# A change to a kernel

A Trainium2 kernel in raw Bass. Each change is traced through the code before it is run; then its result is given, and at the end why.

## The inputs

From the reference program:

~~~python
D_MODEL = 1024
BATCH = 1
SEQ = 512
DEPTH = 1
MEM_LEN = 256
A_HEADS = 8
A_HEAD_DIM = 64
A_WIDTH = A_HEADS * A_HEAD_DIM
MOBA_BLOCK = 256
MOBA_TOPK = 3
Q_BLOCK = 128
G_HEADS = 4
G_WIDTH = D_MODEL - A_WIDTH
G_HEAD_V = G_WIDTH // G_HEADS
G_KEY_WIDTH = G_WIDTH // 2
G_HEAD_K = G_KEY_WIDTH // G_HEADS
G_GATE_RANK = 16
G_GATE_NORM = 16.0
G_CHUNK = 64
MIX_WIDTH = A_WIDTH + G_WIDTH
IN_SPLITS = (A_WIDTH, A_WIDTH, A_WIDTH, G_KEY_WIDTH, G_KEY_WIDTH, G_WIDTH, G_GATE_RANK, G_WIDTH)
IN_COLS = 3 * A_WIDTH + 2 * G_KEY_WIDTH + G_WIDTH + G_GATE_RANK + G_WIDTH
X_HEADS = 4
X_HEAD_DIM = D_MODEL // X_HEADS
D_FF = 4 * D_MODEL
RP_BUCKETS = 32
RP_MAX_DIST = 128
EPS = 1e-6
GMLP_WIDTH = 512
GMLP_GROUPS = 4
GMLP_GROUP_DIM = GMLP_WIDTH // GMLP_GROUPS
CHUNK = 128
ATTN_PATTERNS = ((128, 1), (512, 4), (2048, 16))
N_ATTN_GROUPS = len(ATTN_PATTERNS)
HEADS_PER_GROUP = 4
HEAD_DIM = 128
ATTN_GROUP_WIDTH = HEADS_PER_GROUP * HEAD_DIM
ROPE_DIM = HEAD_DIM // 4
def setup_inputs(seed=0):
    out = dict(first_inputs(seed))
    for name, value in second_inputs(seed + 1).items():
        if name != "x":
            out[name + "_2"] = value
    return out
def setup_inputs(seed=0):
    import zlib
    import numpy as np
    out = dict(_drawn_inputs(seed))
    spreads = {}
    factors = {'norm_xattn': 8.0,
     'norm_mem': 6.001,
     'b_gate_2': 8.0,
     'ln_v_bias_2': 5.854,
     'norm_mlp': 3.855}
    for name, (base, spread) in spreads.items():
        noise = np.random.default_rng([zlib.crc32(name.encode()), seed]).standard_normal(out[name].shape)
        drawn = base * np.exp(spread * noise) if base else spread * noise
        out[name] = __import__('jax').numpy.asarray(drawn.astype(out[name].dtype))
    for name, factor in factors.items():
        out[name] = (out[name] * factor).astype(out[name].dtype)
    return out
~~~

## The kernel

This version passes the check below. Parts that the changes do not touch are left out, as marked.

~~~python
import math
from contextlib import ExitStack
from itertools import chain
import numpy as np
import concourse.bass as bass
from concourse import mybir
F32 = mybir.dt.float32
F32R = mybir.dt.float32r
I32 = mybir.dt.int32
ACT = mybir.ActivationFunctionType
ALU = mybir.AluOpType
AX = mybir.AxisListType
P = 128
T = 512
TT = T // P
D = 1024
KC = D // P
M = 256
MT = M // P
A_HEADS, A_DIM = 8, 64
G_HEADS, G_DK, G_DV, G_RANK = 4, 64, 128, 16
G_NORM = 16.0
X_HEADS, X_DIM = 4, 256
FF = 4096
# ... lines 25 to 27 left out
RADIUS = 64
# ... lines 29 to 33 left out
LEVELS = (64, 32, 16, 8, 4, 2, 1)
# ... lines 35 to 44 left out
NCOLS = _at
# ... lines 46 to 50 left out
def stream_groups():
# ... lines 52 to 60 left out
    for p in range(PATTERNS):
        out += [("w_in_2", 0, D, 1024 + (PATTERNS * n + p) * width, 512) for n in range(3)]
    out += [("w_in_2", 0, D, 512 * n, 512) for n in (1, 0)]
    out += [("w_in_2", 0, D, 1024 + 3 * PATTERNS * width + 512 * n, 512) for n in range(4)]
    out += [("w_branch_a_2", 0, 512, 0, D), ("w_branch_b_2", 0, 512, 0, D)]
    out += [("w_out_2", 0, D, 512 * n, 512) for n in range(2)]
    out += mlp("w_up_2", "w_down_2")
    return out
GROUPS = stream_groups()
# ... lines 70 to 76 stand in the diff
    def __init__(self, n, slot, source, load):
        self.n, self.slot, self.source, self.load = n, slot, source, load
class Step:
# ... lines 80 to 86 stand in the diff
        self.rows, self.half, self.bank, self.blk, self.mid = rows, half, bank, blk, mid
        self.first, self.splits = first, splits
        self.ready, self.qk_ready, self.after = ready, qk_ready, after
        self.tiles, self.gains, self.chunks, self.row, self.row_n = tiles, gains, chunks, row, row_n
        self.of = of
        self.fused = fused
        self.units, self.tiles_free, self.held = units, tiles_free, held
        self.roped, self.packed, self.rstd, self.xn, self.hi, self.xrows, self.smax, self.merged = (
            roped, packed, rstd, xn, hi, xrows, smax, merged)
# ... lines 96 to 101 stand in the diff
class Schedule:
    def __init__(self):
        self.items, self.body, self.open = [], None, []
        self.fills, self.counts = [0] * 8, {}
# ... lines 106 to 109 left out
        self.mine, self.coming = [], [self.unit(("first", t)) for t in range(4)]
# ... lines 111 to 121 left out
    def count(self, name, n):
        c = [self.counts.get(name, 0), 0]
        self.counts[name] = c[0] + n
        if self.body is not None:
            self.open.append((c, ("count", name)))
        return c
    def add(self, kind, banks=(), counts=(), **more):
        fields = dict(more)
        for name, n in dict(counts).items():
            fields[name] = self.count(name, n)
        st = Step(kind, list(banks), [self.fill(b) for b in banks], **fields)
        (self.items if self.body is None else self.body).append(st)
        return st
# ... lines 135 to 147 left out
    def units_of(self, g):
        out, first = [], self.n_units
# ... lines 150 to 177 left out
        elif kind in UNITS:
# ... lines 179 to 182 left out
        self.before = (list(self.fills), dict(self.counts), self.group, self.n_units, self.n_raw, self.n_down)
        self.again = [u.slot for u in self.coming]
    def end_loop(self):
        fills, counts, group, n_units, n_raw, n_down = self.before
# ... lines 187 to 212 left out
    def gemm(self, *args, **more):
        for _ in self.bank_steps(*args, **more):
            pass
    def bank_steps(self, out, major, src, rows=KC, banks=4, halves=1, ready=None, blk=0, mid=None, dst=None, p=None,
             after=None, fused=False, pairs=False, by_tile=False, halved=None, of=None, in_parts=False, banks_at=None):
# ... lines 218 to 224 left out
        steps = halves * banks
        free = [] if g == 0 else [(b, self.fills_of(b)) for b in ((3, 5) if pairs else (self.last_bank,))]
        for i in range(steps):
# ... lines 228 to 231 left out
            splits_lo = None
            if by_tile:
                self.early_free = free
                splits = [self.split_of(u, free) for u in (self.coming[0:2] if i == 0 else [])]
                splits_lo = splits[0:1]
            elif out == "mix" and blk == 1:
                self.early_free = free
                splits = [self.split_of(u, free) for u in (self.coming[0:2] if i == 0 else [])]
            elif in_parts:
                self.early_free, splits = free, []
            elif halved:
                splits = [self.split_of(u, free) for u in (self.coming if i == 0 else [])]
            elif out == "kx":
                self.early_free, splits = free, []
            elif out == "va":
                self.early_free = free
                splits = [self.split_of(u, free) for u in (self.coming[i:i + 1] if i < 2 else [])]
            elif pairs:
                at_step = {0: self.coming[0:4], 2: self.coming[4:6], 3: self.coming[6:7]}.get(i, [])
                when = [("tile", self.count("tile_done", 0), (2 if i == 3 else 0) + j) for j in range(2)]
                splits = [self.split_of(u, free if i == 0 else [when[j]]) for j, u in enumerate(at_step)]
            else:
                at_step = [u for j, u in enumerate(self.coming) if (0 if fused else j * steps // 4) == i]
                splits = [self.split_of(u, free) for u in at_step]
            counts = {"up": {"sq": 1}, "mix": {"yg": 1}, "merge": {"hi": 1, "merged": 1}, "rope": {"packed": 1}, "vx": {"hi": 1}}.get(out, {})
            together_at = (i % 2 == 1) if pairs else i == steps - 1
            halves_ready = halved if i == steps - 1 else None
            st = self.add("gemm", [bank], counts, out=out, major=major, src=src, rows=rows, half=half,
                          first=(b == 0), splits=splits, splits_lo=splits_lo, units=[self.placed(u) for u in self.mine],
                          ready=ready if i == (1 if pairs else steps - 1 if fused else 0) else None, bank=bank, nth=b, halved=halves_ready, blk=blk, mid=mid, dst=dst, p=p,
                          after=after, part=self.count("lo_a", 0))
# ... lines 263 to 269 left out
            elif fused or pairs:
# ... lines 271 to 275 left out
                if pairs and i == 3:
                    st.tiles_free = (0, 1, 2)
                    self.count("tile_done", 3)
            if i == steps - 1:
                self.last_bank = bank
            yield st
    def ahead(self, steps):
        out, self.items = self.items, []
        for _ in steps:
# ... lines 285 to 291 stand in the diff
        self.coming = self.units_of(g + 1)
        if self.body is not None and self.group == self.before[2] + 4:
            for u, slot in zip(self.coming, self.again):
                u.slot = slot
# ... lines 296 to 303 stand in the diff
            splits = []
            for u in self.coming:
                after = place.get(u.slot, -1)
# ... lines 307 to 313 stand in the diff
    value, growth = count
    if turn is None or growth == 0:
        return value + plus
    assert value + plus > 0
    return turn * growth + (value + plus)
# ... lines 319 to 327 left out
def make_schedule():
# ... lines 329 to 331 left out
    def go(steps, n):
        for _ in range(n):
            next(steps, None)
# ... lines 335 to 339 left out
        st = s.add("scale", counts={"rstd": 1, "xn": 1}, src=src, n=tt)
# ... lines 341 to 345 left out
    def transposed(tiles, gains, dst, src, of=None):
        chunks = [4, 5, 6, 7, 0, 1, 2, 3] if src == "mix" else list(range(KC))
        st = s.add("turn", range(KC), {"hi": KC}, tiles=tiles, gains=gains, dst=dst, src=src, chunks=chunks,
                   ready=all_out() if src == "mix" else None, of=of)
        return [(chunks.index(c), st.fill[chunks.index(c)], 1) for c in range(KC)]
    def norm(gain, dst, tiles=TT, of=None):
        return transposed(tiles, [gain] * KC, dst, s.scaled, of)
    def square(mode, tt, half, st, row_n):
        made = s.count(("xg_first", "xg_last")[half], 1)
        s.gained[mode, tt] = made[0]
        sq = s.add("square", counts={"sq_sum": 1}, mode=mode, n=tt, half=half, row_n=row_n, made=made, ready=[(st.bank, st.fill[0], 1)])
# ... lines 357 to 361 left out
    def moments(mode, tt, yg=None):
        st = s.add("moments", (), {"rstd": 1}, mode=mode, n=tt, yg=yg, mean=s.added["mix" if mode == "mix" else (mode, tt)])
        s.rstd_at[mode, tt] = st.rstd[0]
    def apply(mode, tt):
        counts = {"final": {"xn": 1}, "mix": {"xrows": 2}, "last": {}}[mode]
        from_psum = mode == "mix"
        st = s.add("apply", (), counts, mode=mode, n=tt, rstd=[s.rstd_at[mode, tt], 0],
                   made=None if from_psum else [s.gained[mode, tt], 0], ready=s.gained[mode, tt] if from_psum else None)
        s.applied[tt] = st.xrows
        s.scaled_at[tt] = st.xn
    def again(tt):
        made = [s.counts.get("sq_sum", 0), 0]
        guard(("again", tt), ("sq_sum", made), (tt, tt + 1), EPS)
        st = s.add("again", (), {"rstd": 1, "sq_sum": 2}, n=tt, xrows=s.applied[tt], mean=s.added["again", tt])
        s.rstd_at["again", tt] = st.rstd[0]
    def gain(tt):
        st = s.add("gain", (), {"xn": 2}, n=tt, rstd=[s.rstd_at["again", tt], 0])
# ... lines 379 to 381 left out
        st = s.add("turn2", (b, b + 1), mode=mode, n=tt, xn=s.scaled_at[tt])
        s.turned[tt] = st
        return filled_by(st)
    def turned(tt, sides=(0, 1), lowered_too=True):
# ... lines 386 to 389 left out
    def lowered(tt, sides=(0, 1)):
        for g in sides:
            s.add("lowered", n=tt, half=g, of=s.turned[tt], made=s.turned[tt, g].hi)
    def tile_by_tile(steps, work):
        for tt in range(TT):
            go(steps, 1)
            work(tt)
    def ready():
        return [(b, s.fills_of(b), 0) for b in range(4)]
    def all_out():
        return [(b, s.fills_of(b), 0) for b in range(8)]
# ... lines 401 to 408 stand in the diff
        sums = s.count("sum_a", 4)
        s.add("parts", held=s.count("lo_a", 7), sum_a=sums, sq=s.count("sq", 0), dst=dst)
        up()
        down(first=True)
        up()
        down()
        s.begin_loop((CHUNKS - 4) // 2)
        for _ in range(2):
# ... lines 417 to 430 stand in the diff
    s.add("start", n=0, splits=[s.split_of(u, []) for u in s.coming[0:1]])
    act_ready = norm("norm_mix", "act", of="opening")
    s.add("start", n=1, splits=[s.split_of(u, []) for u in s.coming[1:4]])
    s.gemm("glaqk", "T", "act", ready=act_ready, fused=True)
# ... lines 435 to 437 left out
    steps = s.bank_steps("vg", "tok", "act")
# ... lines 439 to 441 left out
    last = len(LEVELS)
    s.levels = {last: s.add("level", SIDE, n=last, qk_ready=qk_ready)}
    go(steps, 4)
    steps = chain(s.bank_steps("rg", "tok", "act"), s.bank_steps("qa", "T", "act"), s.bank_steps("ka", "T", "act"),
                  s.bank_steps("va", "tok", "act", banks_at=(0, 1, 2, 0)))
# ... lines 447 to 458 left out
    for tt in range(MT):
# ... lines 460 to 473 left out
        st = s.add("mem_turn", banks, {"hi": len(chunks)}, chunks=chunks, xn=s.scaled)
# ... lines 475 to 485 left out
    steps = chain(s.bank_steps("kx", "T", "memT", ready=mem_ready, blk=0, banks_at=(0, 1, 0, 1)),
                  s.bank_steps("kx", "T", "memT", blk=1, banks_at=(0, 1, 0, 1)),
                  s.bank_steps("vx", "tok", "memT", banks=2, blk=0), s.bank_steps("vx", "tok", "memT", banks=2, blk=1))
    for p in range(1, A_HEADS // 2):
# ... lines 490 to 502 left out
        else:
            go(steps, 1)
            first = s.items.pop()
# ... lines 506 to 517 left out
    st = s.add("og_turn", (4, 5, 6, 7), {"hi": 4})
# ... lines 519 to 525 left out
    steps = s.bank_steps("qx", "T", "act", ready=act_ready, blk=0)
# ... lines 527 to 530 left out
    steps = s.bank_steps("qx", "T", "act", blk=1)
# ... lines 532 to 541 left out
    xo = s.ahead(s.bank_steps("add", "tok", "mid", dst="x", blk=0, in_parts=True))
# ... lines 543 to 557 left out
    tile_by_tile(s.bank_steps("add", "tok", "mid", dst="x", blk=1), lambda tt: scale("x", tt, "evac"))
# ... lines 559 to 561 left out
    roped = [None]
    def project(p, halved=None, of=None):
        for dst in ("q", "k"):
            yield from s.bank_steps("rope", "T", "act", halved=halved if dst == "q" else None, of=of, dst=dst, p=p, after=roped[0])
            roped[0] = s.add("rope", counts={"roped": 1, "packed": 0}, dst=dst, p=p).roped
    def first_end(steps):
        turned_at = [None] * TT
        for tt in range(TT):
# ... lines 570 to 585 left out
        of = []
        s.add("half", of=of, ready=turned_at[0] + turned_at[1], banks_of=(0, 3))
        lowered(2)
        apply("final", 3)
        turned_at[3] = turn2("final", 3)
        turned(3)
        s.add("half", of=of, ready=[], banks_of=(3, 4))
        s.add("row2", counts={"rstd": 1, "xrows": TT}, made=[s.gained["final", 0], 0])
# ... lines 594 to 600 stand in the diff
        v_ready, mine = ready(), roped[0]
        qk_banks = lambda h: (4, 5) if p == 0 else (4 + h % 2,)
        t_banks = (4, 5) if p == 0 else (6,)
        steps = project(p + 1) if p + 1 < PATTERNS else s.bank_steps("v", "tok", "act")
        qk = s.add("bt_qk", qk_banks(0), {"smax": 1}, h=0, p=p, roped=mine)
        for h in range(B_HEADS):
            go(steps, 1)
            t = s.add("bt_t", t_banks, h=h, p=p, ready=filled_by(qk))
# ... lines 609 to 628 left out
    steps = s.bank_steps("gate", "T", "act", blk=0)
    go(steps, 4)
    s.add("ybsum", ready=attended)
    steps = s.bank_steps("gate", "T", "act", blk=1)
# ... lines 633 to 645 left out
    first = list(s.bank_steps("mix", "tok", "act", ready=merged_ready, blk=0))
    guard("mix", ("sq_mix", first[-1].yg), (4, 8), EPS)
    steps, turned_at = s.bank_steps("mix", "tok", "act", blk=1), []
    for tt in range(TT):
        st = next(steps)
# ... lines 651 to 666 left out
    of = []
# ... lines 668 to 671 left out
    s.add("park", ready=all_out()[4:])
    s.gemm("up", "T", "act", pairs=True, halved=turned_at[2] + turned_at[3], of=of)
    def second_end(steps):
        for tt in range(TT):
            square("last", tt, 0, next(steps), 5)
            if tt >= 1:
                apply("last", tt - 1)
            square("last", tt, 1, next(steps), 5)
# ... lines 680 to 686 stand in the diff
    with ExitStack() as ctx:
        def sem(name):
            return ctx.enter_context(nc.semaphore(name))
        slab_bytes = 212800 + 8 * 1024
        base = -(-nc.sbuf_base // 64) * 64
        ctx.enter_context(nc.sbuf_tensor("slab", [P, slab_bytes], mybir.dt.uint8, align_bytes=64))
        top = [0]
        KB = 1024
        region = {}
# ... lines 696 to 707 left out
        act_hi = place("act_hi", "act", [KC, T], F32R)
        act_lo = place("act_lo", "act", [KC, T], F32R, 16 * KB)
# ... lines 710 to 713 left out
        def const(name, shape, dtype=F32, rows=P):
            n = int(np.prod(shape)) * 4
            t = nc.alloc_sbuf_tensor_at(name, [rows] + shape, dtype, offset=base + region["const"] + cat[0])
# ... lines 717 to 720 left out
        cols = const("cols", [NCOLS])
# ... lines 722 to 725 left out
        rstd = const("rstd", [16])
        phase = cat[0]
# ... lines 728 to 734 left out
        nmax = const("nmax", [A_HEADS, TT])
# ... lines 736 to 791 left out
        sq = place("sq", "v", [4, T])
        s1, s2, s3, s4 = (place(name, "u", [2, 2 * P], skip=2 * n * KB) for n, name in enumerate(("s1", "s2", "s3", "s4")))
        a_hi = place("a_hi", "mid", [7, 2, 2 * P], F32R)
        a_lo = place("a_lo", "mid", [7, 2, 2 * P], F32R, 14 * KB)
        t2 = place("t2", "mid", [WORDS], skip=28 * KB)
# ... lines 797 to 802 stand in the diff
        sums = {dst: place(f"sums_{dst}", where, [4, 2, 512]) for dst, where in (("x", "y"), ("y", "x"))}
        sums_of = {dst: {f"q{n}": sums[dst][:, k] for k, n in enumerate((1, 6, 5, 7))} for dst in "xy"}
        slot = lambda name, n, shape, skip=0: place(name, *(("y", shape, F32, 8 * KB * n + skip) if n < 2 else
# ... lines 806 to 826 left out
        psum = ctx.enter_context(nc.psum_tensor("banks", [P, 8, 512], F32))
# ... lines 828 to 830 left out
        x_dram = nc.dram_tensor("x_dram", [P, TT * D], F32).ap()
# ... lines 832 to 836 left out
        hi_w = sem("hi_w")
        lo_w = sem("lo_w")
        hi_made = sem("hi_made")
# ... lines 840 to 846 stand in the diff
        xn_made = sem("xn_made")
        x_rows = sem("x_rows")
        x_in = [sem(f"x_in{tt}") for tt in range(TT)]
# ... lines 850 to 858 left out
        smax, shares_made, row_scored = sem("smax"), sem("shares_made"), sem("row_scored")
# ... lines 860 to 863 left out
        packed, roped = sem("packed"), sem("roped")
# ... lines 865 to 871 left out
        merged = sem("merged")
        stored = sem("stored")
# ... lines 874 to 877 left out
        sq_mix, sq_sum, mean_made = sem("sq_mix"), sem("sq_sum"), sem("mean_made")
# ... lines 879 to 896 left out
        def wait_ready(eng, ready, turn):
            for b, count, plus in ready:
                wait(eng, bank_free[b], at(count, turn, plus))
# ... lines 900 to 918 left out
        def block_sums(eng, st, turn):
            eng.wait_ge(sq_made, at(st.sq, turn))
            wait(eng, lo_a, at(st.held, turn))
            eng.tensor_tensor(s1[:], sq[:, 0:2, low_], sq[:, 2:4, low_], ALU.add).then_inc(sum_a, 1)
            eng.wait_ge(sum_a, at(st.sum_a, turn, 1))
            eng.tensor_tensor(s3[:], sq[:, 0:2, top_], sq[:, 0:2, low_], ALU.subtract).then_inc(sum_a, 1)
            eng.tensor_tensor(s2[:], s1[:], sq[:, 0:2, top_], ALU.subtract).then_inc(sum_a, 1)
            eng.wait_ge(sum_a, at(st.sum_a, turn, 3))
            eng.tensor_tensor(s4[:], sq[:, 2:4, top_], s2[:], ALU.subtract).then_inc(sum_a, 1)
# ... lines 928 to 933 stand in the diff
            if st.out == "kx":
                return kx[:, 4 * st.blk + b, :], psum[:, st.bank, 0:M], 1.0, b in (1, 2)
# ... lines 936 to 954 left out
        def _(sp):
            for tt in range(TT):
                sp.dma_start(x[:, tt, :], a["x"][P * tt:P * tt + P, :]).then_inc(x_in[tt], 16)
# ... lines 958 to 962 left out
            def load(kind, slot, tile, free, turn):
# ... lines 964 to 968 left out
                else:
                    sp.dma_start(w_down[:, slot, :], src).then_inc(down_in[slot], 16)
            n = 0
            while n < len(s.loads):
# ... lines 973 to 984 left out
                if s.loads[n][0] == "raw" and turns > 2:
                    with sp.Fori(0, turns) as turn:
# ... lines 987 to 991 left out
                    n += 1
            for tt in range(TT):
# ... lines 994 to 1000 stand in the diff
            def product(out_ap, lhs, rhs, start, stop):
                pe.matmul(out_ap, lhs[0], rhs[0], start=start, stop=False)
# ... lines 1003 to 1008 left out
            def begin(bank, count, turn):
                wait(pe, bank_free[bank], at(count, turn))
            def gemm(st, turn):
                if st.fused is None:
                    return
                if st.halved is not None:
                    half_of(st.fused, 1, st.halved, turn)
                    return
                if not st.fused:
                    begin(st.bank, st.fill[0], turn)
                if st.after == "yb" and st.half == 0 and st.bank == 0:
                    pe.wait_ge(yb_split, 1)
                for k in range(st.rows):
                    tile = k // 2 + st.half * (st.rows // 2)
                    if (st.first or st.fused) and k % 2 == 0:
                        pe.wait_ge(lo_w, at(st.units[tile][0], turn, 1))
                    if st.rows == 4 and st.out == "add" and st.first and st.half == 0 and k == 0:
                        pe.wait_ge(lo_a, at(st.part, turn))
                    if st.ready is not None:
                        wait_ready(pe, st.ready[k:k + 1], turn)
                    for one in st.fused or (st,):
                        if st.fused and k == 0:
                            begin(one.bank, one.fill[0], turn)
                        mm = contract(one, k, tile)
                        if k == st.rows - 1:
                            mm.then_inc(bank_done[one.bank], 1)
                    if k % 2 == 1 and tile in st.tiles_free:
                        mm.then_inc(tile_done, 1)
# ... lines 1037 to 1087 left out
            def handle(st, turn):
# ... lines 1089 to 1093 left out
                elif k == "half":
                    first, end = st.banks_of
# ... lines 1096 to 1325 left out
                elif k == "bt_pv":
# ... lines 1327 to 1330 left out
                    if st.p == 0:
                        lower, upper = (psum[:, b, :] for b in st.banks)
                        low, up = slice(0, RADIUS), slice(RADIUS, P)
# ... lines 1334 to 1359 left out
        def _(act):
            step = [0]
            def then(ins):
                step[0] += 1
                ins.then_inc(act_step, 1)
                act.wait_ge(act_step, step[0])
# ... lines 1366 to 1386 left out
            def gemm(st, turn):
# ... lines 1388 to 1437 left out
                elif st.out == "merge":
                    act.wait_ge(merged, at(st.merged, turn, 1))
                    act.activation(act_hi[:, 4 * st.half + b, :], gate[st.half][:, b, :], ACT.Copy).then_inc(hi_made, 1)
            def handle(st, turn):
                k = st.kind
                if k == "start":
                    split(st, turn)
                    if st.n == 1:
                        act.wait_ge(glr_in, 16)
                        act.wait_ge(pad_made, 2)
                        act.activation(g_both[:, :, 0:G_RANK], g_raw[:], ACT.Copy).then_inc(glr_hi, 1)
                        act.activation(g_both[:, :, 2 * G_RANK:3 * G_RANK], g_raw[:], ACT.Copy).then_inc(glr_hi, 1)
                elif k == "gemm":
# ... lines 1451 to 1456 stand in the diff
                            b, count = st.of[j]
                            act.wait_ge(bank_done[b], at(count, turn))
                            part_hi(st, j, turn)
# ... lines 1460 to 1470 stand in the diff
                    act.wait_ge(sq_made, at(st.sq, turn))
                    for j in range(7):
# ... lines 1473 to 1488 left out
                elif k == "square":
                    tt, part = st.n, slice(512 * st.half, 512 * st.half + 512)
                    halves = [sumsq[:, 4 + tt:5 + tt], sumsq[:, 8 + tt:9 + tt]]
# ... lines 1492 to 1501 left out
                elif k == "moments":
# ... lines 1503 to 1507 left out
                    first = one(sumsq, 4)
                    if st.mode == "final":
                        first = one(sumsq, 12)
# ... lines 1511 to 1516 left out
                elif k == "again":
                    tt = st.n
                    halves = [sumsq[:, tt:tt + 1], sumsq[:, 12 + tt:13 + tt]]
# ... lines 1520 to 1555 left out
                elif k == "farprep":
                    act.wait_ge(cum_made, 2)
                    then(act.activation(q_far[:], cum[:], ACT.Exp, scale=1.0 / G_NORM))
                    last = cum[:].rearrange("q c (t n) -> q c t n", t=TT)[:, :, :, P - 1]
# ... lines 1560 to 1645 left out
                elif k == "lnv":
# ... lines 1647 to 1649 left out
                    act.activation(rstd[:, 0:TT], lnv[:, 0:TT], ACT.Exp, scale=-0.5).then_inc(rstd_made, 1)
                elif k == "ya":
                    act.wait_ge(merged, at(st.merged, turn, 1))
                    act.activation(mid_hi[0][:, st.n, :], ya_sum[:, st.n % 2, :], ACT.Copy).then_inc(hi_made, 1)
                elif k == "ybsplit":
                    act.wait_ge(yb_sum, 1)
                    wait_ready(act, st.ready, turn)
                    act.activation(mid_hi[1][:], u_b[0][:], ACT.Copy).then_inc(hi_made, 1)
# ... lines 1658 to 1661 left out
        def _(dve):
            step = [0]
            def then(ins):
                step[0] += 1
                ins.then_inc(dve_step, 1)
                dve.wait_ge(dve_step, step[0])
            def split(st, turn):
                for n, slot, kind, raw, load, free in st.splits_lo:
                    split_waits(dve, free, turn)
# ... lines 1671 to 1698 stand in the diff
                if plain is not None and not plain[3]:
                    filled()
                    dve.tensor_scalar(plain[0], plain[1], plain[2], None, ALU.mult).then_inc(bank_free[b], 1)
                elif st.out == "vx":
                    part = slice(512 * st.blk, 512 * st.blk + 512)
                    dve.wait_ge(hi_made, at(st.hi, turn, 1))
                    dve.tensor_tensor(vx_lo[:, b, part], psum[:, b, :], vx_hi[:, b, part], ALU.subtract).then_inc(bank_free[b], 1)
                elif st.out == "rg":
                    dve.wait_ge(sig_made, b + 1)
                    dve.tensor_tensor(sg[:, b, :], psum[:, b, :], sg[:, b, :], ALU.mult).then_inc(bank_free[b], 1)
                elif st.out == "add":
# ... lines 1710 to 1712 left out
                    if st.after == "x_back":
                        dve.wait_ge(x_back[st.nth], 16)
                    part = dst[:, st.nth, col0:col0 + 512]
                    dve.tensor_tensor(part, psum[:, b, :], part, ALU.add).then_inc(bank_free[b], 1)
                elif st.out == "up":
                    dve.wait_ge(bank_free[b], at(st.fill[0], turn, 1))
                    dve.tensor_tensor(sq[:, b, :], sq[:, b, :], sq[:, b, :], ALU.mult).then_inc(sq_made, 1)
# ... lines 1720 to 1724 left out
                elif st.out == "mix":
                    dve.wait_ge(row_in, 16 * 4)
                    dve.wait_ge(sq_mix, at(st.yg, turn, 1))
                    cols_of = slice(512 * st.blk, 512 * st.blk + 512)
                    dve.tensor_tensor(h_tok[:, st.nth, cols_of], psum[:, b, :], row[:, cols_of], ALU.mult).then_inc(bank_free[b], 1)
                elif st.out == "bra":
                    filled()
                    g = gate[st.half][:, b, :]
                    dve.tensor_tensor(g, psum[:, b, :], g, ALU.mult).then_inc(bank_free[b], 1)
                elif st.out == "merge":
# ... lines 1735 to 1737 left out
                    dve.tensor_tensor(ga, ga, gb, ALU.add).then_inc(merged, 1)
                    split(st, turn)
                    if (st.half, b) == (1, TT - 1):
                        dve.wait_ge(hi_made, at(st.hi, turn, 1))
                        dve.tensor_tensor(act_lo[:, 4 + b, :], ga, act_hi[:, 4 + b, :], ALU.subtract).then_inc(bank_free[b], 1)
            def handle(st, turn):
                k = st.kind
                if k == "start":
                    split(st, turn)
                    if st.n == 1:
                        dve.wait_ge(glr_hi, 2)
                        for n in range(2):
                            hi, lo = (slice(k * G_RANK, k * G_RANK + G_RANK) for k in (2 * n, 2 * n + 1))
                            dve.tensor_tensor(g_both[:, :, lo], g_raw[:], g_both[:, :, hi], ALU.subtract).then_inc(glr_lo, 1)
                elif k == "gemm":
# ... lines 1753 to 1758 stand in the diff
                        dve.wait_ge(bank_done[b], at(st.fill[t], turn, 1))
                        kept = INTO[st.n] in sums_of[st.dst]
                        if kept:
                            part = sums_of[st.dst][INTO[st.n]][:, t, :]
                        else:
                            rows, cols = INTO[st.n]
                            part = dst[:, 2 * rows + t, 512 * cols:512 * cols + 512]
                        if st.first and (kept or st.dst == "y"):
# ... lines 1767 to 1770 left out
                elif k == "parts":
# ... lines 1772 to 1774 left out
                    if st.dst == "y":
                        dve.wait_ge(parked, 16)
                elif k == "scale":
                    src, dst = (mem, memn) if st.src == "mem" else (x, y)
                    tt = st.n
                    dve.wait_ge(rstd_made, at(st.rstd, turn, 1))
                    dve.tensor_scalar(dst[:, tt, :], src[:, tt, :], rstd[:, tt:tt + 1], None, ALU.mult).then_inc(xn_made, 1)
                elif k == "square" and st.half == 1:
# ... lines 1783 to 1785 left out
                    dve.tensor_tensor(gained[st.mode][:, st.n, 512:D], src[:, st.n, 512:D], row[:, 512:D], ALU.mult).then_inc(xg_last, 1)
                    dve.wait_ge(xg_last, at(st.made, turn, 1))
                elif k == "apply":
                    tt, xg = st.n, gained[st.mode]
                    r = rstd[:, tt:tt + 1]
                    dve.wait_ge(rstd_made, at(st.rstd, turn, 1))
                    if st.mode == "mix":
                        wait_ready(dve, st.ready, turn)
                    else:
                        dve.wait_ge(xg_first, at(st.made, turn, 1))
                    if st.mode == "final":
                        dve.wait_ge(row2_in, 16)
                        dve.scalar_tensor_tensor(h_tok[:, tt, :], xg[:, tt, :], r, row2[:], ALU.mult, ALU.mult).then_inc(xn_made, 1)
                    elif st.mode == "mix":
                        dve.wait_ge(x_rows, TT)
                        for half in range(2):
                            part = slice(512 * half, 512 * half + 512)
                            dve.scalar_tensor_tensor(x[:, tt, part], xg[:, tt, part], r, x[:, tt, part], ALU.mult, ALU.add
                                                     ).then_inc(x_rows, 1)
                        dve.wait_ge(x_rows, at(st.xrows, turn, 2))
                    else:
# ... lines 1807 to 1813 stand in the diff
                    dve.wait_ge({"sq_sum": sq_sum, "sq_mix": sq_mix}[signal], at(count, turn, 1))
                    mean = sumsq[:, st.chunks[0]:st.chunks[1]]
                    dve.tensor_scalar(mean, mean, st.half, None, ALU.add).then_inc(mean_made, 1)
                elif k == "gain":
                    tt = st.n
                    dve.wait_ge(rstd_made, at(st.rstd, turn, 1))
# ... lines 1820 to 1824 left out
                elif k == "lowered":
                    g = st.half
                    b = st.of.banks[g]
                    dve.wait_ge(hi_made, at(st.made, turn, 1))
# ... lines 1829 to 1831 left out
                elif k == "turn":
                    dve.wait_ge(cols_in, 16)
                    for n_c, c in enumerate(st.chunks):
                        b, n = n_c, P * st.tiles
                        dve.wait_ge(hi_made, at(st.hi, turn, n_c + 1))
# ... lines 1837 to 1861 left out
                elif k == "level":
                    dve.wait_ge(own_clear, 1)
                    dve.wait_ge(const_in, 32)
                    if st.n < len(LEVELS):
                        size = LEVELS[st.n]
                        halves = lambda ap: ap.rearrange("q n (b s l) -> q n b s l", s=2, l=size)[:, :, :, 1, :]
# ... lines 1868 to 2085 left out
        def _(pool):
# ... lines 2087 to 2097 left out
            def handle(st, turn):
                k = st.kind
                if k == "tsum":
                    if st.ready is not None:
                        wait_ready(pool, st.ready, turn)
                    first = [4 * c for c in st.held]
# ... lines 2104 to 2106 left out
                    pool.tensor_tensor(t1[:], w_down[:, 1, :], w_down[:, 0, :], ALU.subtract).then_inc(sum_w, 1)
                    pool.wait_ge(down_in[3], at(landed_at, turn, 16))
                    pool.wait_ge(sum_w, at(first, turn, 1))
                    pool.tensor_tensor(t2[:], w_down[:, 3, :], t1[:], ALU.subtract).then_inc(sum_w, 1)
                    pool.tensor_tensor(w_down[:, 1, :], w_down[:, 3, :], w_down[:, 1, :], ALU.subtract).then_inc(sum_w, 1)
                    pool.wait_ge(down_in[2], at(landed_at, turn, 16))
                    pool.wait_ge(sum_w, at(first, turn, 2))
# ... lines 2114 to 2131 stand in the diff
                        pool.wait_ge(hi_made, at(st.hi, turn, 1))
                        pool.tensor_tensor(act_lo[:, 4 * st.half + b, :], gate[st.half][:, b, :], act_hi[:, 4 * st.half + b, :],
                                           ALU.subtract).then_inc(bank_free[b], 1)
# ... lines 2135 to 2169 left out
                    pool.dma_start(ws_t[:], a["w_spatial_t"]).then_inc(ws_in, 16)
                    pool.dma_start(bs_row[:].rearrange("q g t -> q (g t)"), a["b_spatial_2"].partition_broadcast(P)).then_inc(ws_in, 16)
                elif k == "park":
# ... lines 2173 to 2186 stand in the diff
                    if st.n == TT - 1 and st.mode != "last":
                        if st.mode == "mix":
                            wait_ready(pool, st.ready, turn)
                        else:
                            pool.wait_ge(xg_first, at(st.made, turn, 1))
                            pool.wait_ge(xg_last, at(st.made, turn, 1))
                        if st.mode == "final":
# ... lines 2194 to 2196 left out
                elif k == "row2":
                    for tt in range(TT):
                        pool.wait_ge(rstd_made, at(st.rstd, turn, 1))
                        pool.wait_ge(xg_first, at(st.made, turn, tt + 1))
                        pool.wait_ge(xg_last, at(st.made, turn, tt + 1))
                        pool.tensor_scalar(x[:, tt, :], y[:, tt, :], rstd[:, 4 + tt:5 + tt], None, ALU.mult).then_inc(x_rows, 1)
# ... lines 2203 to 2273 left out
def lay_out(inputs):
# ... lines 2275 to 2278 left out
    for name, r0, rows, c0, n in GROUPS:
# ... lines 2280 to 2288 left out
    up = inputs["w_gate_up"][0]
# ... lines 2290 to 2307 left out
~~~

## The check

Each version is built for the chip and then run in the instruction-level simulator with its race detector on. The run must end, and the outputs must be finite and agree with the reference within bounds. A version can fail by a data race, a semaphore race, a deadlock, NaN or inf, wrong values, a read of memory that it has not written, or a refusal by the build. The simulator fills memory that was never written with NaN and refuses most reads of bytes that still belong to an earlier tile. The race detector takes semaphore waits and drains, with what follows from them, as order. Queue order serves between TensorE's matmuls and transposes, except in the row-tile case below; on another engine it does not order a compute instruction's write after an earlier compute instruction's read, whatever the distance. It also counts as data races, when nothing orders them, two engines on one PSUM bank and 32-partition quadrant, reads included; two matmuls from different row tiles of one tiling mode into one bank and quadrant; and two Pool instructions in which different Q7 cores both read or both write the same 16 partitions, the cores being counted from each operand's start partition. A wait on an engine's compute instruction covers its earlier compute instructions. Most reads of SBUF or PSUM bytes last written under another tensor's name are refused, padding included.

## Change 1, to the kernel above

~~~diff
--- before.py
+++ after.py
@@ -70,7 +70,7 @@
 RAW = 2
 def seven(g):
     name, row0 = GROUPS[g][:2]
-    return name in ("w_down", "w_down_2") and row0 < FF - 2 * T
+    return name in ("w_down", "w_down_2") and row0 < FF - T
 UNITS = ("b11", "b21", "t2", "t1", "t3", "b22", "t4")
 INTO = ("q1", (0, 0), "q6", "q5", "q7", (0, 1), (1, 0))
 class Unit:
@@ -80,7 +80,7 @@
     def __init__(self, kind, banks, fill, *, n=0, h=0, p=None, out=None, major=None, src=None, dst=None, rows=KC,
                  half=0, first=False, splits=(), ready=None, bank=0, blk=0, mid=None,
                  after=None, tiles=TT, gains=(), chunks=(), row=None, row_n=0, qk_ready=None,
-                 of=None, fused=(), units=(), tiles_free=(), held=None, roped=None, packed=None, rstd=None, xn=None, hi=None, xrows=None, smax=None, merged=None, nmax=None, part=None, sum_a=None, sq=None, nth=0, halved=False, mode=None, made=None, splits_lo=None, yg=None, banks_of=(0, TT), mean=None, sq_sum=None):
+                 of=None, fused=(), units=(), tiles_free=(), held=None, roped=None, packed=None, rstd=None, xn=None, hi=None, xrows=None, smax=None, merged=None, nmax=None, part=None, sum_a=None, sq=None, nth=0, halved=False, mode=None, made=None, splits_lo=None, yg=None, banks_of=(0, TT), mean=None, sq_sum=None, last=False):
         self.kind, self.banks, self.fill = kind, banks, fill
         self.n, self.h, self.p = n, h, p
         self.out, self.major, self.src, self.dst = out, major, src, dst
@@ -96,6 +96,7 @@
         self.part, self.sum_a, self.sq = part, sum_a, sq
         self.nth, self.halved, self.mode, self.made = nth, halved, mode, made
         self.yg, self.banks_of = yg, banks_of
+        self.last = last
         self.mean, self.sq_sum = mean, sq_sum
         self.nmax = nmax
         self.splits_lo = splits if splits_lo is None else splits_lo
@@ -285,7 +286,7 @@
             pass
         out, self.items = self.items, out
         return out
-    def products(self, dst, first=False):
+    def products(self, dst, first=False, last=False):
         g = self.group
         self.group += 1
         self.mine = self.coming
@@ -296,8 +297,12 @@
         place = {u.slot: j for j, u in enumerate(self.mine)}
         ends = []
         squared = self.count("sq", 0)
-        sums = self.add("sums", counts={"sum_a": 4}, sq=squared, held=self.count("lo_a", 0)).sum_a
-        held = self.count("lo_a", 7)
+        if last:
+            sums, held = None, self.count("lo_a", 4)
+            self.add("whole", held=held, sq=squared)
+        else:
+            sums = self.add("sums", counts={"sum_a": 4}, sq=squared, held=self.count("lo_a", 0)).sum_a
+            held = self.count("lo_a", 7)
         for j in range(7):
             bank = 4 + 2 * (j % 2)
             banks = (bank, bank + 1)
@@ -307,7 +312,7 @@
                 if after + 1 == j:
                     splits.append(self.split_of(u, [ends[after]] if after >= 0 else [(3, self.fills_of(3))]))
             ends.append((bank + 1, self.cell(self.fills[bank + 1] + 1, ("bank", bank + 1))))
-            yield self.add("product", banks, n=j, dst=dst, first=first, splits=splits,
+            yield self.add("product", banks, n=j, dst=dst, first=first, last=last, splits=splits,
                            units=[self.placed(self.mine[j])], held=held, of=ends, sum_a=sums, sq=squared)
         self.last_bank = 5
 def at(count, turn, plus=0):
@@ -401,8 +406,8 @@
     def filled_by(st):
         return [(b, f, 1) for b, f in zip(st.banks, st.fill)]
     def run_mlp(dst, after_last, last):
-        def up(after=None):
-            s.gemm("up", "T", "act", pairs=True, dst=dst, after=after)
+        def up():
+            s.gemm("up", "T", "act", pairs=True, dst=dst)
         def down(first=False):
             for _ in s.products(dst, first):
                 pass
@@ -417,14 +422,13 @@
             up()
             down()
         s.end_loop()
-        s.add("whole", held=s.count("lo_a", 1), sq=s.count("sq", 0), dst="parts")
-        up(after="fold")
-        after_last()
-        steps = s.bank_steps("add", "tok", "parts", rows=4, halves=2, dst=dst)
-        go(steps, 1)
-        s.add("whole", held=s.count("lo_a", 4), sq=s.count("sq", 0), dst="act")
-        go(steps, 16)
-        s.add("unpark", ready=ready(), dst=dst)
+        up()
+        for st in s.products(dst, last=True):
+            taken = filled_by(st)
+            if st.n == 0:
+                after_last(taken)
+                s.add("unpark", ready=taken, dst=dst)
+            s.add("fold", n=st.n, ready=taken, dst=dst)
         last(s.bank_steps("add", "tok", "act", rows=4, halves=2, dst=dst, by_tile=True))
     for tt in range(TT):
         scale("x", tt, "x")
@@ -594,7 +598,7 @@
         s.project0 = project(0, turned_at[2] + turned_at[3], of)
         go(s.project0, 4)
     s.gemm("up", "T", "act", ready=act_ready, pairs=True)
-    run_mlp("x", lambda: s.add("load2", ready=all_out()), first_end)
+    run_mlp("x", lambda taken: s.add("load2", ready=taken), first_end)
     go(s.project0, 16)
     for p in range(PATTERNS):
         s.gemm("v2", "tok", "act", p=p)
@@ -680,7 +684,7 @@
             moments("last", tt)
         next(steps, None)
         apply("last", 3)
-    run_mlp("y", lambda: None, second_end)
+    run_mlp("y", lambda taken: None, second_end)
     return s
 def two_blocks(nc, a, out):
     s = make_schedule()
@@ -797,6 +801,7 @@
         t1 = place("t1", "more", [WORDS])
         t4 = place("t4", "more", [WORDS], skip=4 * KB)
         w_down = nc.alloc_sbuf_tensor_at("w_down", [P, 4, WORDS], F32, offset=base + region["const"] + phase)
+        x_late = nc.alloc_sbuf_tensor_at("x_late", [P, TT, D], F32, offset=base + region["const"] + phase)
         top_, low_ = slice(0, 2 * P), slice(2 * P, T)
         parts = (sq[:, 0:2, top_], sq[:, 2:4, top_], s2[:], s1[:], s3[:], s4[:], sq[:, 2:4, low_])
         part_sums = (0, 0, 3, 1, 2, 4, 0)
@@ -840,7 +845,7 @@
         down_in = [sem(f"down_in{n}") for n in range(4)]
         sum_w = sem("sum_w")
         tile_done = sem("tile_done")
-        fold_made, parked, x_again = sem("fold_made"), sem("parked"), sem("x_again")
+        parked, x_again = sem("parked"), sem("x_again")
         sq_made = sem("sq_made")
         hi_a, lo_a, sum_a = sem("hi_a"), sem("lo_a"), sem("sum_a")
         rstd_made = sem("rstd_made")
@@ -928,6 +933,9 @@
         def part_lo(eng, st, j, turn):
             eng.wait_ge(hi_a, at(st.held, turn, j + 1))
             eng.tensor_tensor(a_lo[:, j], parts[j], a_hi[:, j], ALU.subtract).then_inc(lo_a, 1)
+        def quarters(dst):
+            rows_of = {"x": x, "y": y}[dst]
+            return [rows_of[:, 2 * rows:2 * rows + 2, 512 * cols_:512 * cols_ + 512] for rows in range(2) for cols_ in range(2)]
         def copies_of(st):
             b, half = st.nth, st.half
             full = psum[:, st.bank, :]
@@ -994,7 +1002,7 @@
                 for half in range(2):
                     cols_of = slice(512 * half, 512 * half + 512)
                     sp.wait_ge(out_made, 2 * tt + half + 1)
-                    sp.dma_start(out[P * tt:P * tt + P, cols_of], x[:, tt, cols_of]).then_inc(stored, 16)
+                    sp.dma_start(out[P * tt:P * tt + P, cols_of], x_late[:, tt, cols_of]).then_inc(stored, 16)
             sp.wait_ge(stored, 16 * 2 * TT)
         @block.tensor
         def _(pe):
@@ -1451,6 +1459,8 @@
                     gemm(st, turn)
                 elif k == "product":
                     split(st, turn)
+                    if st.last:
+                        return
                     act.wait_ge(sq_made, at(st.sq, turn))
                     for j in (st.n - 1, st.n) if st.n == 6 else (st.n - 1,):
                         if j >= 0:
@@ -1460,11 +1470,8 @@
                 elif k == "whole":
                     act.wait_ge(sq_made, at(st.sq, turn))
                     act.wait_ge(lo_a, at(st.held, turn))
-                    if st.dst == "parts":
-                        act.activation(a_hi[:, 2], sq[:, 0:2, low_], ACT.Copy).then_inc(hi_a, 1)
-                    else:
-                        for c in range(4):
-                            act.activation(act_hi[:, c, :], sq[:, c, :], ACT.Copy).then_inc(hi_a, 1)
+                    for c in range(4):
+                        act.activation(act_hi[:, c, :], sq[:, c, :], ACT.Copy).then_inc(hi_a, 1)
                 elif k == "split":
                     split(st, turn)
                 elif k == "parts":
@@ -1671,28 +1678,30 @@
                     dve.wait_ge(hi_w, at(n, turn, 1))
                     dve.tensor_tensor(w_lo[:, slot, :], landed(kind, raw), w_hi[:, slot, :], ALU.subtract).then_inc(lo_w, 1)
             def fold(st):
-                q = sums_of[st.dst]
-                dst = {"x": x, "y": y}[st.dst]
-                x11, x12, x21, x22 = (dst[:, 2 * rows:2 * rows + 2, 512 * cols:512 * cols + 512]
-                                      for rows in range(2) for cols in range(2))
-                dve.tensor_tensor(x11, x11, q["q1"], ALU.add)
-                then(dve.tensor_tensor(q["q6"], q["q6"], q["q1"], ALU.add))
-                dve.tensor_tensor(x12, x12, q["q6"], ALU.add)
-                then(dve.tensor_tensor(q["q7"], q["q7"], q["q6"], ALU.add))
-                then(dve.tensor_tensor(x21, x21, q["q7"], ALU.add))
-                if st.dst == "y":
-                    dve.tensor_tensor(x22, q["q7"], q["q5"], ALU.add)
-                else:
-                    then(dve.tensor_tensor(q["q7"], q["q7"], q["q5"], ALU.add))
-                    dve.tensor_tensor(x22, x22, q["q7"], ALU.add)
-                dve.tensor_tensor(x12, x12, q["q5"], ALU.add).then_inc(fold_made, 1)
-                dve.wait_ge(fold_made, "xy".index(st.dst) + 1)
+                q, (x11, x12, x21, x22) = sums_of[st.dst], quarters(st.dst)
+                if st.n > 0:
+                    wait_ready(dve, st.ready, None)
+                if st.n == 1:
+                    dve.tensor_tensor(x11, x11, q["q1"], ALU.add)
+                elif st.n == 2:
+                    then(dve.tensor_tensor(q["q6"], q["q6"], q["q1"], ALU.add))
+                elif st.n == 3:
+                    then(dve.tensor_tensor(q["q1"], q["q6"], q["q5"], ALU.add))
+                elif st.n == 4:
+                    then(dve.tensor_tensor(q["q7"], q["q7"], q["q6"], ALU.add))
+                    if st.dst == "y":
+                        dve.tensor_tensor(x22, q["q7"], q["q5"], ALU.add)
+                    else:
+                        then(dve.tensor_tensor(q["q5"], q["q7"], q["q5"], ALU.add))
+                        dve.tensor_tensor(x22, x22, q["q5"], ALU.add)
+                elif st.n == 5:
+                    dve.tensor_tensor(x12, x12, q["q1"], ALU.add)
+                elif st.n == 6:
+                    then(dve.tensor_tensor(x21, x21, q["q7"], ALU.add))
             def gemm(st, turn):
                 late = st.out == "merge" or st.out == "up" and st.nth == TT - 1
                 if not late:
                     split(st, turn)
-                if st.after == "fold" and st.bank == 0:
-                    fold(st)
                 b = st.bank
                 filled = lambda: wait(dve, bank_done[b], at(st.fill[0], turn, 1))
                 plain = copies_of(st)
@@ -1753,6 +1762,8 @@
                     gemm(st, turn)
                 elif k == "split":
                     split(st, turn)
+                elif k == "fold":
+                    fold(st)
                 elif k == "product":
                     dst = {"x": x, "y": y}[st.dst]
                     for t, b in enumerate(st.banks):
@@ -1807,7 +1818,7 @@
                         dve.wait_ge(x_again, 16)
                         for half in range(2):
                             part = slice(512 * half, 512 * half + 512)
-                            dve.scalar_tensor_tensor(x[:, tt, part], xg[:, tt, part], r, x[:, tt, part], ALU.mult, ALU.add
+                            dve.scalar_tensor_tensor(x_late[:, tt, part], xg[:, tt, part], r, x_late[:, tt, part], ALU.mult, ALU.add
                                                      ).then_inc(out_made, 1)
                 elif k == "guard":
                     signal, count = st.made
@@ -2114,18 +2125,14 @@
                     pool.tensor_tensor(t4[:], w_down[:, 2, :], t2[:], ALU.subtract).then_inc(sum_w, 1)
                 elif k == "sums":
                     block_sums(pool, st, turn)
-                elif k == "product":
+                elif k == "product" and not st.last:
                     for j in (st.n - 1, st.n) if st.n == 6 else (st.n - 1,):
                         if j >= 0:
                             part_lo(pool, st, j, turn)
                 elif k == "whole":
-                    pool.wait_ge(hi_a, at(st.held, turn, 1))
-                    if st.dst == "parts":
-                        pool.tensor_tensor(a_lo[:, 2], sq[:, 0:2, low_], a_hi[:, 2], ALU.subtract).then_inc(lo_a, 1)
-                    else:
-                        for c in range(4):
-                            pool.wait_ge(hi_a, at(st.held, turn, c + 1))
-                            pool.tensor_tensor(act_lo[:, c, :], sq[:, c, :], act_hi[:, c, :], ALU.subtract).then_inc(lo_a, 1)
+                    for c in range(4):
+                        pool.wait_ge(hi_a, at(st.held, turn, c + 1))
+                        pool.tensor_tensor(act_lo[:, c, :], sq[:, c, :], act_hi[:, c, :], ALU.subtract).then_inc(lo_a, 1)
                 elif k == "gemm":
                     if st.out == "merge" and (st.half, st.bank) != (1, TT - 1):
                         b = st.bank
@@ -2173,14 +2180,11 @@
                     wait_ready(pool, st.ready, turn)
                     pool.dma_start(x_dram, x[:].rearrange("q t d -> q (t d)")).then_inc(parked, 16)
                 elif k == "unpark" and st.dst == "y":
-                    pool.wait_ge(fold_made, 2)
-                    wait_ready(pool, st.ready[0:1], turn)
-                    pool.dma_start(x[:].rearrange("q t d -> q (t d)"), x_dram).then_inc(x_again, 16)
+                    wait_ready(pool, st.ready, turn)
+                    pool.dma_start(x_late[:].rearrange("q t d -> q (t d)"), x_dram).then_inc(x_again, 16)
                 elif k == "square" and st.half == 0:
                     wait_ready(pool, st.ready, turn)
                     pool.wait_ge(row_in, 16 * st.row_n)
-                    if st.mode == "final":
-                        pool.wait_ge(fold_made, 1)
                     src = x if st.mode == "final" else y
                     pool.tensor_tensor(gained[st.mode][:, st.n, 0:512], src[:, st.n, 0:512], row[:, 0:512], ALU.mult).then_inc(xg_first, 1)
                 elif k == "apply":
~~~

### Trace

1. Hunks in order.
- `seven`: bound moves from `FF - 2 * T` (3072) to `FF - T` (3584). The down group at row 3072 becomes seven units.
- `Step`: field `last`.
- `products`: with `last`, a `whole` step and `held = count("lo_a", 4)` replace `sums` and the 7.
- `run_mlp`: the tail is `up()`, then seven products, each followed by `fold`. `load2` and `unpark` follow product 0.
- `x_late`: same offset as `w_down`, [P, 4, 1024] F32.
- Semaphore `fold_made` goes. `quarters` is added. The output DMA reads `x_late`.
- ACT: a last product only splits; `whole` writes `act_hi`.
- DVE: `fold` by n; `apply` "last" uses `x_late`.
- Pool: last product skipped, `whole` writes `act_lo`, `unpark` targets `x_late`, and `square` drops its `fold_made` wait.

2. Do the chunks still pair up? One `up` precedes `run_mlp` (up0). Then come up1, down0, up2, down1. The loop runs (8-4)/2 = 2 turns of two pairs, up3 to up6 and down2 to down5. The tail is up7, down6 by products, down7 by `add`. Rows are 512·n: down6 is at 3072 < 3584, hence seven; down7 is at 3584, hence plain. `add` with rows=4, halves=2 uses tiles k//2 + half·2 = 0..3, four units. The counts agree.

3. Are down6's units split in time? `up()` has pairs=True: `{0: self.coming[0:4], 2: self.coming[4:6], 3: self.coming[6:7]}` covers all seven. In the product steps the coming group is down7, four units. With product slots s..s+6 and contiguous rotation over 8, down7 takes s+7, s, s+1, s+2. The first has `after` = -1 and is split at j=0 once the last up matmul into bank 3 is done; the others go at j=1, 2, 3 after the matching product. The next group would take s+3..s+6, and by_tile's `free` is (5, fills), product 6's upper bank. Slot allocation and `end_loop` are left out, so contiguity after the loop is not shown; the consumer code is nevertheless the generic one.

4. Do `hi_a` and `lo_a` remain paired? The old tail raised both by 1 and then by 4; now only 4. ACT's `whole` makes four `hi_a` increments and Pool four on `lo_a`. Pool waits for held+1..held+4. ACT waits for `lo_a` at held, the total through down5's seven parts. PE's `add` waits at `st.part`, taken after the 4, so all `act_lo` chunks are in. The base passed to products is still the count before this step's additions, as with the 7. PE's product waits are left out.

5. Can `whole` overwrite `act_hi` while up7 reads it? `sq=squared` is the total after up7. The fourth square waits for `bank_free` of bank 3, which follows that bank's evacuation and hence the last up matmul. ACT's `wait_ge(sq_made, ...)` therefore follows those reads, and Pool's `act_lo` writes follow through `hi_a`. Products contract `a_hi`/`a_lo`, and `whole` no longer touches these.

6. Are the fold sums right? INTO is q1, x11, q6, q5, q7, x12, x21.
- n=1: x11 += q1, after product 1 added its own term.
- n=2: q6' = q6 + q1.
- n=3: q1' = q6' + q5.
- n=4: q7' = q7 + q6'; x22 gets q7' + q5.
- n=5: x12 += q1', i.e. q6' + q5.
- n=6: x21 += q7'.

The old block gave x12 q6' + q5, x21 q7', and x22 q7' + q5. For "x", q5 is overwritten at n=4 after its last other reader, n=3. For "y", x22 is assigned in both versions. The values match.

7. Does DVE have waits between these? Each n>0 starts with `wait_ready(dve, st.ready, None)` on that product's two banks, which covers earlier DVE instructions, including the write of q1 at product 0. n=3 overwrites q1, read at n=1 and n=2; n=2's `then` wait covers both reads. At n=4 the x22 add follows a `then` in the "x" case, and for "y" follows `then` on q7. x12 at n=5 has no increment, but n=6's `then` comes later and its wait covers it. The following `add` reads x quarters, all before that wait. Ordered.

8. Pool's `square` loses `fold_made`. For "final", Pool writes y, where sums_x lived, and reads x. Its `ready` is `[(st.bank, st.fill[0], 1)]`, the tile evacuated by DVE in the down7 gemm, issued after fold 6. That DVE increment covers every fold. The removed wait is subsumed, and both waits naming `fold_made` are gone.

9. The new alias: can `unpark` write `x_late` while `w_down` is being read? `w_down` is four 1024-word slots, by t1/t4 spacing of 4 KB, so both are 16 KB and the extent does not grow. Pool waits for `bank_free` of product 0's banks. DVE reached that evacuation after all low splits of up7, the late one (t4) included. Each low split had waited for `hi_w`, so ACT's reads are before it. Pool's own tsum reads: t4's split depends on `sum_w` in ACT's unprinted `split`; Pool's t4 is its last sum and lands before t4 can be consumed. Pool waited for `down_in` 2 and 3, and its sums read slots 0 and 1. No later seven group exists, so SP loads no more `w_down`.

10. Is `x_dram` complete at that reload? DVE's `parts` for "y" waits for `parked` 16, and product 0's evacuation follows it. sums_y stays in x until fold 6, which explains the separate destination. DVE's "last" waits for `x_again` 16 before reading `x_late`, so all 16 KB have been written under that name. SP waits for `out_made` before each half's store, and halves are disjoint. Whether another constant after `phase` is live during the last norm (sumsq, a scratch of the squares) is left out of the print.

11. `load2` moves to product 0 of the first MLP. Its destinations are partly left out. Were they behind `phase`, step 9's argument covers them. Were they in y, they would meet live sums, but y is also overwritten by the "final" gained rows, so lasting constants there would be implausible. No printed line shows a clash.

12. Could the early waits lock? Pool's `unpark` and `load2` need product 0, which needs parts from down5 and units split in up7; neither needs a later Pool instruction. Pool's `whole` stands before them and needs only ACT's copies. DVE folds wait on banks DVE itself has just freed. No cycle is visible.

13. Weighing: every printed suspicion closes. The riskiest new access is the reload DMA into `x_late` over `w_down`, closed by `wait_ready(pool, st.ready, turn)` on product 0's banks. What remains rests on unseen placements and slot numbering. The forecast is a pass.

Verdict before the run: it passes the check (chance of passing: 77 in 100).

### Result

The version passed the check. It also gave the right result on a Trainium2 chip.

## Why change 1 passed

A near version failed with a data race:

~~~text
RaceCondition: Single-core race (core 0)
READ(x_tok_49) without proper synchronization with prior op WRITE(x_tok_49) which is DVE instruction #569, but this READ is only synchronized with DVE instructions through #563.
Prior Instruction I-12304 : DVE TensorTensor wait:S[bank_done7]>=44 out=[dt.float32@x_tok_49_set+1024:[[4096, 128], [1, 512]]] in=[dt.float32@banks_set+3584:[[4096, 128], [1, 512]], dt.float32@x_tok_49_set+1024:[[4096, 128], [1, 512]]] op=AluOpType.add  update:S[bank_free7]++1
[cut]
~~~

From that version to this one:

~~~diff
--- before.py
+++ after.py
@@ -1680,4 +1680,6 @@
             def fold(st):
                 q, (x11, x12, x21, x22) = sums_of[st.dst], quarters(st.dst)
+                if st.n > 0:
+                    wait_ready(dve, st.ready, None)
                 if st.n == 1:
                     dve.tensor_tensor(x11, x11, q["q1"], ALU.add)
~~~

Each `fold` with n above 0 reads what DVE has just written; fold 0 does nothing. Product 1 uses banks 6 and 7 and adds them into x11. Then fold 1 issues `dve.tensor_tensor(x11, x11, q["q1"], ALU.add)` on the same queue.

The line that keeps this right is `wait_ready(dve, st.ready, None)` under `if st.n > 0`. It waits for `bank_free` of both of that product's banks, and those increments sit on the two adds themselves.

The near version lacks those two lines. Its message names DVE instruction #569 as the earlier write: an add from `banks_set+3584`, which is 7 × 512 and so bank 7, into `x_tok_49_set+1024`, the x11 row of t = 1, with `bank_free7` incremented. The later read was synchronized only through #563. That read is likely fold 1's read of x11; the printed part does not name it.

The deciding rule comes from the message and the check: on VectorE a same-engine read after write needs a wait or an explicit drain; the Trainium skill's VectorE page agrees that the DRAIN does not make it safe. On the other folds, the waits with `then` cover the chained q6, q1, q7 and q5 results. The chip result was right for this version; the near version on a chip is not run.

The trace in hindsight. The forecast was right. Step 7 decided it: it tested DVE against itself and closed on the wait on the product's two banks, the very line the near version lacks.

Step 8 is false in "both waits naming `fold_made` are gone": three went, one on DVE and two on Pool. Step 9 is false in "its sums read slots 0 and 1": t2 also reads slot 3, and t4 reads slot 2. The conclusion stands, since DVE's low split of t4 comes after Pool's last sum.

Steps 3, 9 and 11 rested partly on left-out lines: slot numbering after the loop, ACT's `split`, and the `load2` destinations. The pass settles those doubts for the simulator's check, and the correct chip run found no wrong result from them.

To carry over. When one block of VectorE arithmetic is spread between the evacuations that feed it, check that a wait or an explicit drain before each piece covers the VectorE writes that it reads, since queue order alone does not order that read.
